# A change to a kernel

A Trainium2 kernel in Tile. Each change is traced through the code before it is run; then its result is given, and at the end why.

## The inputs

From the reference program:

~~~python
D_MODEL = 1024
BATCH = 1
SEQ = 512
DEPTH = 2
CHUNK = 64
Q_BLOCK = 128
N_A_LAYERS = DEPTH // 2
N_B_LAYERS = DEPTH - N_A_LAYERS
A_HEADS = 8
A_HEAD_DIM = D_MODEL // (2 * A_HEADS)
B_HEADS = 16
B_HEAD_DIM = D_MODEL // B_HEADS
LEFT_CHUNKS = 8
BAND_CHUNKS = LEFT_CHUNKS + 1
MAX_REL_DIST = 256
D_FF = -(-8 * D_MODEL // (3 * 256)) * 256
ROPE_THETA = 10000.0
LN_EPS = 1e-5
SUBLN_EPS = 1e-5
DEEPNORM_ALPHA = (2 * DEPTH) ** 0.25
DEEPNORM_BETA = (8 * DEPTH) ** -0.25
DEPTH_2 = 1
D_MIX = D_MODEL
D_A = D_MIX // 2
D_B = D_MIX - D_A
A_HEADS_2 = 4
A_BLOCK = 128
A_HEAD_DIM_2 = D_A // A_HEADS_2
B_HEADS_2 = 4
B_DK = D_B // 2
B_DV = D_B
B_HEAD_K = B_DK // B_HEADS_2
B_HEAD_V = B_DV // B_HEADS_2
B_GATE_RANK = 16
B_GATE_TAU = 16.0
D_FF_2 = 4 * D_MODEL
D_IN = 2 * D_A + 2 * B_DK + 2 * B_DV + B_GATE_RANK
EPS = 1e-6
_drawn_inputs = setup_inputs
def setup_inputs(seed=0):
    out = dict(first_inputs(seed))
    for name, value in second_inputs(seed + 1).items():
        if name != "x":
            out[name + "_2"] = value
    return out
def setup_inputs(seed=0):
    import zlib
    import numpy as np
    out = dict(_drawn_inputs(seed))
    spreads = {}
    factors = {'a_subln_g': 6.804,
     'b_rel_bias': 5.287,
     'gmlp_ln_g_2': 10.06,
     'gmlp_ln_b_2': 24.146,
     'gla_out_g_2': 2.927,
     'gmlp_bs_2': 3.905,
     'gmlp_out_g_2': 3.164}
    for name, (base, spread) in spreads.items():
        noise = np.random.default_rng([zlib.crc32(name.encode()), seed]).standard_normal(out[name].shape)
        drawn = base * np.exp(spread * noise) if base else spread * noise
        out[name] = __import__('jax').numpy.asarray(drawn.astype(out[name].dtype))
    for name, factor in factors.items():
        out[name] = (out[name] * factor).astype(out[name].dtype)
    return out
~~~

## The kernel

This version passes the check below. Parts that the changes do not touch are left out, as marked.

~~~python
import math
from contextlib import ExitStack
import numpy as np
import concourse.bass as bass
import concourse.tile as tile
from concourse import mybir
from concourse._compat import with_exitstack
F32 = mybir.dt.float32
F32R = mybir.dt.float32r
AF = mybir.ActivationFunctionType
OP = mybir.AluOpType
AX = mybir.AxisListType
PE, SP = mybir.EngineType.PE, mybir.EngineType.SP
PSUM = bass.MemoryType.PSUM
S, D = 512, 1024
NT = S // 128
KT = D // 128
FF, FF2 = 2816, 4096
ALPHA = 4 ** 0.25
LAMBDA_INIT = 0.8 - 0.6 * math.exp(-0.3 * 0)
NEG = float(np.finfo(np.float32).min)
EPS_LN, EPS_2 = 1e-5, 1e-6
A_ORDER = (0, 8, 1, 2, 3, 9, 4, 5, 10, 6, 7, 11)
B_ORDER = A_ORDER
A_RATE, B_RATE = (3.6, 28, 2.0), (2.0, 54, 1.25)
A_PRIO, B_PRIO = None, 40
DELAY = 3
BB = 2
WO2, AT = (4, 4, 0, 0), ((0, 4), (0, 4), (0, 2))
TAIL, SPARE = (6, 7), ((11, 12), (10, 11, 12, 14))
TWO, LENT2 = 12, {"a": (0, 0, 0, 0), "b": (0, 1, 0, 1)}
FAST, FAST1 = range(4, 22), range(4, 14)
def _rope():
    inv = np.float32(10000.0) ** (-np.arange(0, 64, 2, dtype=np.float32) / np.float32(64))
    ang = inv[:, None].astype(np.float32) * np.arange(S, dtype=np.float32)[None, :]
    c, s = np.cos(ang).astype(np.float32), np.sin(ang).astype(np.float32)
    return np.concatenate([c, c, c, c]), np.concatenate([-s, s, -s, s])
class Weights:
    def __init__(self, nc, raw, pairs, specs, units, lent, n_raw, n_pairs):
        self.nc, self.raw, self.pairs, self.specs, self.units, self.lent = nc, raw, pairs, specs, units, lent
        self.room, self.n_pairs, self.lender = [n_raw, 1, 3], n_pairs, [None, None]
        self.loaded, self.split, self.released = 0, 0, 0
        self.r, self.p, self.extra, self.added = {}, {}, set(), set()
    def load(self, parts=0):
        i = self.loaded
        src, (a, b), n, c = self.specs[i]
        place = self.lent.get(i, 0)
        t = self.lender[place - 1]() if place else self.raw.tile([128, 1024], F32, name="wraw")
        v = t[:, c:c + a * b].rearrange("p (a b) -> p a b", a=a)
        if n is not None:
            self.nc.gpsimd.memset(t[:, :a * b], 0.0)
            v = v[:, :, :n]
        self.r[i] = t
        self.loaded += 1
        self.room[place] -= 1
        if parts:
            part = lambda a, m: a[:, m * a.shape[1] // parts:(m + 1) * a.shape[1] // parts]
            return lambda m: self.nc.sync.dma_start(part(v, m), part(src, m))
        self.nc.sync.dma_start(v, src)
    def _used(self, i):
        self.room[self.lent.get(i, 0)] += 1
        return self.r.pop(i)
    def _source(self, i, part):
        while self.loaded <= i + (part not in (None, 0, "b0")):
            self.load()
        tt = self.nc.vector.tensor_tensor
        if part in ("a0", "b1"):
            (e0, e1), (o0, o1) = ((t[:, :512], t[:, 512:]) for t in (self.r[i + (part == "b1")], self.r[i + (part == "a0")]))
        if part == "a0":
            tt(o0, e1, e0, op=OP.subtract)
            tt(e1, o1, e1, op=OP.subtract)
            tt(o1, o1, o0, op=OP.subtract)
            return self._used(i + 1)[:, :], None
        if part == "a1":
            return self._used(i)[:, :], None
        if part == "b0":
            return self.r[i][:, :], None
        if part == "b1":
            tt(e1, e1, e0, op=OP.subtract)
            tt(e1, e1, o1, op=OP.subtract)
            tt(e0, o0, e1, op=OP.add)
            self._used(i)
            return self._used(i + 1)[:, :512], None
        if part is None:
            return self._used(i)[:, :], None
        if part == 0:
            return self.r[i][:, 512:], None
        if part == 1:
            return self.r[i + 1][:, :], None
        if part == 3:
            return self._used(i + 1)[:, :], None
        (a11, a12), (a21, a22) = ((t[:, :512], t[:, 512:]) for t in (self.r[i + 1], self.r[i]))
        tt(a22, a21, a22, op=OP.add)
        tt(a21, a11, a21, op=OP.subtract)
        def more():
            tt(a11, a22, a11, op=OP.subtract)
            tt(a12, a12, a11, op=OP.subtract)
        return self._used(i)[:, :], more
    def _split(self, pool, steps=1, name=None):
        i, part = self.units[self.split]
        t, between = self._source(i, part)
        (a, b) = (t.shape[1] // 128, 128) if part is not None else self.specs[i][1]
        if name:
            both = pool.tile([128, 2048], F32, name=name).bitcast(F32R)
            hi, lo = both[:, :1024], both[:, 1024:]
        else:
            hi = pool.tile([128, 1024], F32R, name="whi")
            lo = pool.tile([128, 1024], F32R, name="wlo")
        n = a * b // steps
        def step(steps):
            for s in steps:
                sl = slice(s * n, (s + 1) * n)
                self.nc.scalar.activation(hi[:, sl], t[:, sl], AF.Copy)
                if between:
                    between()
                if self.split in self.added:
                    self.nc.scalar.activation(lo[:, sl], t[:, sl], AF.Copy, scale=-1.0)
                    self.nc.gpsimd.dma_start(lo[:, sl], t[:, sl], accum_op=OP.add)
                    continue
                self.nc.vector.tensor_tensor(lo[:, sl], t[:, sl], hi[:, sl].bitcast(F32), op=OP.subtract)
        step(range((steps + 1) // 2))
        self.p[self.split] = tuple(w[:, :a * b].rearrange("p (a b) -> p a b", a=a) for w in (hi, lo))
        self.split += 1
        rest = lambda: step(range((steps + 1) // 2, steps))
        return rest
    def _loads(self):
        while self.loaded < len(self.specs) and self.room[self.lent.get(self.loaded, 0)]:
            self.load()
    def ahead(self, pool, n, name=None):
        for _ in range(n):
            self.extra.add(self.split)
            self._split(pool, name=name)
        self._loads()
    def fill(self, steps=0):
        if steps:
            return self._split(self.pairs, steps)
        while self.split < min(self.released + self.n_pairs + len(self.extra), len(self.units)):
            self._split(self.pairs)
        self._loads()
    def get(self, i):
        return self.p[i]
    def done(self, i):
        del self.p[i]
        assert i == self.released, (i, self.released)
        self.extra.discard(i)
        self.released += 1
        self.fill()
@with_exitstack
def body(ctx, tc, ins, out, stop=None, dbg=None):
    nc = tc.nc
    ts = lambda i: slice(i * 128, (i + 1) * 128)
    def bcast(src, n):
        return bass.AP(tensor=src.tensor, offset=src.offset, ap=[[0, 128], [1, n]])
    def cols(w, r0, nk, c0, n):
        ld = w.shape[-1]
        return bass.AP(tensor=w.tensor, offset=w.offset + r0 * ld + c0, ap=[[ld, 128], [128 * ld, nk], [1, n]])
    specs, units, lent, at = [], [], {}, {}
    def spec(key, w, r0, nk, c0, n, pad=None, unit=True):
        if unit:
            at[key] = len(units)
            units.append((len(specs), None))
        specs.append((cols(w, r0, nk, c0, n), (nk, pad or n), n if pad else None, 0))
    def spec_pair(key, w, c0, c1, fast):
        if fast:
            for part in range(4):
                at[key, part] = len(units)
                units.append((len(specs), part))
        for m, c in ((1, c1), (0, c0)) if fast else ((0, c0), (1, c1)):
            if fast and key[-1] >= 7 and len(specs) % 4 == 0:
                lent[len(specs)] = 1
            spec((key, "one", m), w, 0, 8, c, 128, unit=not fast)
    def rows(key, w, n):
        for k in range(n):
            spec((key, k), w, 128 * k, 1, 0, D)
    wqkv = ins["a_w_qkv"]
    for n in A_ORDER:
        if n < 8:
            for w in (0, 1) if n == 0 else (1, 0):
                spec(("aq" if w == 0 else "ak", n), wqkv, 0, 8, 1024 * w + 128 * n, 128)
        else:
            for s in range(2):
                spec(("av", n - 8, s), wqkv, 512 * s, 4, 2048 + 256 * (n - 8), 256)
    rows("awo", ins["a_w_o"], 8)
    def ffn_specs(l):
        w = ins["ffn_w_in"][l]
        for f in range(22):
            spec_pair(("f", l, f), w, 128 * f, FF + 128 * f, f in FAST)
        rows(("fo", l), ins["ffn_w_out"][l], 22)
    ffn_specs(0)
    wkv, wq = ins["kv_w"], ins["b_w_q"]
    for n in B_ORDER:
        if n < 8:
            for w in (0, 1) if n == 0 else (1, 0):
                spec(("bq" if w == 0 else "bk", n), wkv if w else wq, 0, 8, 128 * n, 128)
        else:
            for s in range(2):
                spec(("bv", n - 8, s), wkv, 512 * s, 4, 1024 + 256 * (n - 8), 256)
    rows("bwo", ins["b_w_o"], 8)
    ffn_specs(1)
    win = ins["w_in_2"]
    for n, c0 in (("zq", 1024), ("zk", 1280)):
        for f in range(2):
            spec((n, f), win, 0, 8, c0 + 128 * f, 128)
    spec("zlr", win, 0, 8, 2560, 16, 128)
    for n, c0 in (("zvb", 1536), ("zg", 2048), ("zv", 512), ("zu", 0)):
        for s in range(4):
            spec((n, s), win, 256 * s, 2, c0, 512)
    for k in (4, 5, 6, 7, 0, 1, 2, 3):
        spec(("wo2", k), ins["w_out_2"], 128 * k, 1, 0, D)
    for f in range(16):
        spec_pair(("f1", f), ins["w_ff1_2"], 256 * f, 256 * f + 128, f in FAST1)
    w, added = ins["w_ff2_2"], set()
    def spec_two(key, q, kind, transfer):
        for n in range(2):
            at[key, kind, q, n] = len(units)
            if n in transfer:
                added.add(len(units))
            units.append((len(specs), kind + str(n)))
        for odd in (0, 1) if kind == "a" else (1, 0):
            c = 512 if kind == "a" and odd else 0
            if LENT2[kind][(2 * q + odd) % 4]:
                lent[len(specs)] = 2
            specs.append((cols(w, 256 * q + 128 * odd, 1, c, 1024 - c), (1, 1024 - c), None, c))
    for q in range(TWO):
        spec_two("f2", q, "a", (0, 1) if q % 2 else (0,))
    second = []
    for q in range(TWO):
        second.append(("b", q))
        spec_two("f2", q, "b", (0,))
        if q % 3 == 2 and 2 * TWO + 2 * (q // 3) + 2 <= 28:
            for k in range(2 * TWO + 2 * (q // 3), 2 * TWO + 2 * (q // 3) + 2):
                second.append(("one", k))
                spec(("f2", k), w, 128 * k, 1, 0, D)
    tail_f2 = [k for k in range(2 * TWO, 32) if ("one", k) not in second]
    for k in tail_f2:
        spec(("f2", k), w, 128 * k, 1, 0, D)
    const = ctx.enter_context(tc.tile_pool(name="const", bufs=1))
    raw = ctx.enter_context(tc.tile_pool(name="raw", bufs=3))
    pairs = ctx.enter_context(tc.tile_pool(name="pairs", bufs=5))
    small = ctx.enter_context(tc.tile_pool(name="small", bufs=4))
    psum = ctx.enter_context(tc.tile_pool(name="psum", bufs=8, space=PSUM))
    dram = ctx.enter_context(tc.tile_pool(name="dram", bufs=1, space=bass.MemoryType.DRAM))
    ctx.enter_context(tc.manual_schedule(engines={SP}))
    ones = const.tile([128, 1], F32, name="ones")
    mhalf = const.tile([128, 8], F32, name="mhalf")
    x = [const.tile([128, D], F32, name=f"x{t}") for t in range(NT)]
    xh = const.tile([128, KT, S], F32R, name="xh")
    xl = const.tile([128, KT, S], F32R, name="xl")
    W = Weights(nc, raw, pairs, specs, units, lent, 3, 5)
    W.added = added
    def load_x(t):
        nc.sync.dma_start(x[t], ins["x"][0, ts(t), :])
    def half_x(t, c):
        sl = slice(512 * c, 512 * c + 512)
        nc.sync.dma_start(x[t][:, sl], ins["x"][0, ts(t), sl])
    half_x(0, 0)
    half_x(0, 1)
    first = W.load(2)
    first(0)
    half_x(1, 0)
    half_x(1, 1)
    first(1)
    W.load()
    load_x(2)
    load_x(3)
    W.load()
    ident = const.tile([128, 128], F32, name="ident")
    nc.gpsimd.memset(ident, 1.0)
    nc.gpsimd.affine_select(ident, ident, pattern=[[-1, 128]], compare_op=OP.is_equal, fill=0.0, base=0,
                            channel_multiplier=1)
    nc.vector.memset(ones, 1.0)
    nc.vector.memset(mhalf, -0.5)
    gb = const.tile([128, 2, D], F32, name="gb")
    def rsqrt(r, v, scale, eps):
        n = v.shape[-1]
        u = small.tile([128, 8], F32, name="rs_in")
        nc.vector.tensor_scalar(u[:, :n], v, scale, eps, op0=OP.mult, op1=OP.add)
        nc.gpsimd.tensor_tensor(r, u[:, :n], mhalf[:, :n], op=OP.pow)
    def passes(ps, lhs, rhs, first, last, lsel, rsel):
        for n, (a, b) in enumerate(((0, 0), (0, 1), (1, 0))):
            nc.tensor.matmul(ps, lhs[a][lsel], rhs[b][rsel], start=first and n == 0, stop=last and n == 2)
    def bank(*shape):
        return psum.tile([128, *(shape or (512,))], F32, name="ps")
    def load_gb(g, b=None):
        nc.sync.dma_start(gb[:, 0], bcast(g, D))
        if b is not None:
            nc.sync.dma_start(gb[:, 1], bcast(b, D))
    def transposed(t, y=None):
        y = x[t] if y is None else y
        for c in range(2):
            p = bank(4, 128)
            for k in range(4):
                nc.tensor.transpose(p[:, k, :], y[:, ts(4 * c + k)], ident)
            hi, lo = (w[:, 4 * c:4 * c + 4, ts(t)] for w in (xh, xl))
            nc.scalar.activation(hi, p, AF.Copy)
            nc.vector.tensor_tensor(lo, p, hi.bitcast(F32), op=OP.subtract)
    def layer_norm(t, banks):
        st = small.tile([128, 8], F32, name="ln_st")
        for c in range(2):
            y = x[t][:, c * 512:(c + 1) * 512]
            nc.vector.scalar_tensor_tensor(y, y, ALPHA, banks[c], op0=OP.mult, op1=OP.add, accum_out=st[:, c:c + 1])
        nc.vector.tensor_scalar(st[:, 2:3], st[:, 0:1], st[:, 1:2], -1.0 / D, op0=OP.add, op1=OP.mult)
        for c in range(2):
            y = x[t][:, c * 512:(c + 1) * 512]
            nc.scalar.activation(banks[c], y, AF.Square, bias=st[:, 2:3], accum_out=st[:, 3 + c:4 + c])
        for c in range(2):
            sl = slice(c * 512, (c + 1) * 512)
            y = x[t][:, sl]
            nc.vector.scalar_tensor_tensor(y, y, st[:, 2:3], gb[:, 0, sl], op0=OP.add, op1=OP.mult)
        nc.vector.tensor_scalar(st[:, 5:6], st[:, 3:4], st[:, 4:5], 1.0 / D, op0=OP.add, op1=OP.mult)
        rsqrt(st[:, 6:7], st[:, 5:6], 1.0, EPS_LN)
        for c in range(2):
            sl = slice(c * 512, (c + 1) * 512)
            y = x[t][:, sl]
            nc.vector.scalar_tensor_tensor(y, y, st[:, 6:7], gb[:, 1, sl], op0=OP.mult, op1=OP.add)
    todo = {}
    def later(slot, f, *a):
        todo.setdefault(slot, []).append((f, a))
    def run_slots(stream=(), rate=(0, 0, 0), prio=None):
        stream, spent, quota = list(stream), 0.0, 0.0
        for slot in range(max(todo) + 1):
            quota += rate[0] if slot < rate[1] else rate[2]
            units = []
            while stream and spent < quota:
                cost, f = stream.pop(0)
                spent += cost
                units.append(f)
            parts = todo.get(slot, [])
            for n in range(max(len(parts), len(units))):
                if n < len(parts):
                    f, a = parts[n]
                    with tc.high_priority(prio) if prio else ExitStack():
                        f(*a)
                if n < len(units):
                    units[n]()
        for _, f in stream:
            f()
        todo.clear()
    class Out:
        def __init__(self, key, order, operand):
            self.key, self.order, self.operand = key, list(order), operand
            self.banks, self.act, self.ran = {}, {}, set()
        def __call__(self, k, t, halves=(0, 1)):
            if t not in self.banks:
                self.banks[t] = [bank(), bank()]
            if k not in self.act:
                self.act[k] = self.operand(k)
            w = W.get(at[self.key, k])
            act = self.act[k]
            first, last = k == self.order[0], k == self.order[-1]
            for n, (a, b) in enumerate(((0, 0), (0, 1), (1, 0))):
                for c in halves:
                    nc.tensor.matmul(self.banks[t][c], act[a][:, ts(t)], w[b][:, 0, c * 512:(c + 1) * 512],
                                     start=first and n == 0, stop=last and n == 2,
                                     skip_group_check=self.order[0] < 0)
        def done(self, k):
            W.done(at[self.key, k])
    def out_phase(o, finish, after, tail, spare=None, last=None):
        head = [k for k in o.order[:-tail] if k >= 0 and k not in o.ran]
        for n, k in enumerate(head):
            if spare and n in spare[0]:
                spare[1]()
            for t in range(NT):
                o(k, t)
            o.done(k)
        for t in range(NT):
            if last and t == NT - 1:
                return last(o, o.order[-tail:])
            for n, k in enumerate(o.order[-tail:]):
                o(k, t)
                if t == NT - 1:
                    o.done(k)
                if t >= 2 and n == tail // 2 - 1:
                    after(t - 2)
            finish(t, o.banks[t])
    def two_parts(o, key, n_two, second, view, slots, tmp, z5):
        tt, order = nc.vector.tensor_tensor, [-1, *o.order]
        for t in range(NT):
            o.banks[t] = [bank(), bank()]
        o.order = order
        parts = {}
        def split(b, name, v):
            hi, lo = slots(b, name)
            nc.scalar.activation(hi, v, AF.Copy)
            tt(lo, v, hi.bitcast(F32), op=OP.subtract)
            parts[b, name] = hi, lo
        def blocks(b):
            v = view(b)
            return [v[:, :, tile, half] for half in range(2) for tile in range(2)]
        def first(b):
            (a11, a12, a21, a22), (s1, s2) = blocks(b), tmp
            tt(s1, a21, a22, op=OP.add)
            split(b, "S1", s1)
            tt(s2, s1, a11, op=OP.subtract)
            split(b, "S2", s2)
            split(b, "A11", a11)
            tt(a21, a11, a21, op=OP.subtract)
            split(b, "S3", a21)
            tt(a11, a12, s2, op=OP.subtract)
        def then(b):
            a11, a12, a21, a22 = blocks(b)
            split(b, "A12", a12)
            split(b, "S4", a11)
            split(b, "A22", a22)
        def product(unit, half, q, name, t0, c, begin):
            w, act = W.get(at[unit]), parts[q // 2, name]
            for m in range(2):
                for n, (i, j) in enumerate(((0, 0), (0, 1), (1, 0))):
                    nc.tensor.matmul(o.banks[t0 + m][c], act[i][:, q % 2, ts(m)], w[j][:, 4 * half:4 * half + 4],
                                     start=begin and n == 0, stop=False, skip_group_check=True)
        u = [t.rearrange("p a b -> p (a b)") for t in tmp]
        def part_a():
            first(0)
            for q in range(n_two):
                if q % 2 == 0 and q + 2 < n_two:
                    first(q // 2 + 1)
                product((key, "a", q, 0), 0, q, "S1", 0, 1, q == 0)
                product((key, "a", q, 0), 1, q, "S2", 2, 1, q == 0)
                W.done(at[key, "a", q, 0])
                product((key, "a", q, 1), 0, q, "A11", 0, 0, q == 0)
                if q == n_two - 1:
# ... lines 422 to 431 left out
        for m in range(2):
            tt(o.banks[2 + m][0], o.banks[2 + m][0], u[m], op=OP.add)
            tt(o.banks[2 + m][1], o.banks[2 + m][0], z5[:, m], op=OP.add)
        for kind, q in second:
            if kind == "one":
                for t in range(NT):
                    o(q, t)
                o.done(q)
                continue
            if q % 2 == 0 and q + 2 < n_two:
                then(q // 2 + 1)
            product((key, "b", q, 0), 0, q, "A12", 0, 0, False)
# ... lines 444 to 447 left out
    def out_units(o):
        ks = [(t, k) for t in range(2) for k in range(5)] + [(t, k) for k in (5, 6) for t in range(2)]
        return [(1.3, lambda k=k, t=t: o(k, t)) for t, k in ks]
# ... lines 451 to 465 left out
        def run(key, p, a, b):
            w = W.get(at[key])
            for k in range(KT):
                passes(p[:, a:b], w, (xh, xl), k == 0, k == KT - 1, (slice(None), k), (slice(None), k, slice(a, b)))
# ... lines 470 to 488 left out
    def pair_keys(key, fast):
        return [(key, "pair")] if fast else [(key, "one", m) for m in range(2)]
    class Blocks:
        def __init__(self, f, th, tl, z):
            self.f, self.t, self.n, self.z = f, (th, tl), 0, z
# ... lines 494 to 497 left out
            def whole(j, h):
                sl = (slice(None), slice(4 * j, 4 * j + 4), half[h])
                tt(f[j][:, :, half[h]], xh[sl].bitcast(F32), xl[sl].bitcast(F32), op=OP.add)
            def parts(j, h):
                hi, lo = (t[:, j, :, half[h]] for t in self.t)
                v = f[j][:, :, half[h]]
                nc.scalar.activation(hi, v, AF.Copy)
                tt(lo, v, hi.bitcast(F32), op=OP.subtract)
# ... lines 506 to 516 left out
            def product(part, h, dst, src, j, right):
                w = W.get(at[key, part])
                for k in range(4):
                    sel = (slice(None), 4 * j + k) if src[0] is xh else (slice(None), j, k)
                    passes(dst, w, src, k == 0, k == 3, (slice(None), 4 * h + k),
                           (*sel, slice(256 * right, 256 * right + 256)))
# ... lines 523 to 542 left out
    def part_project(key, state, part):
        if part == 0:
            state[key] = bank()
        p, w = state[key], W.get(at[key])
        for k in range(2 * part, 2 * part + 2):
            passes(p, w, (xh, xl), k == 0, k == KT - 1, (slice(None), k), (slice(None), k))
        if part == 3:
            W.done(at[key])
            return state.pop(key)
    def part_values(name, g, t, s, p):
        w = W.get(at[name, g, s])
        for k in range(4 * s, 4 * s + 4):
            passes(p, (xh, xl), w, k == 0, k == KT - 1, (slice(None), k, ts(t)), (slice(None), k % 4))
        if t == NT - 1:
            W.done(at[name, g, s])
    def projections(order, project, values):
        stream = []
        for n in order[1:]:
            if n < 8:
                stream += [(1.3, lambda n=n, w=w, c=c: project(n, w, c)) for w in (1, 0) for c in range(4)]
            else:
                stream += [(1.3, lambda g=n - 8, t=t, c=c: values(g, t, c)) for t in range(NT) for c in range(2)]
        return stream
    def stacked(pool, qk, j, which, p, hi, lo, scale=0.125, moved=True):
        if j not in qk:
            both = pool.tile([128, 4 * S], F32, name="qk").bitcast(F32R)
            qk[j] = [both[:, n * S:n * S + S] for n in range(4)]
            kl = pool.tile([128, 2 * S], F32, name="kl").bitcast(F32R)
            qk[j] += [kl[:, :S], kl[:, S:]]
        part, rows, sc = qk[j], (slice(0, 64), slice(64, 128)), scale if which == 0 else 1.0
        if which == 1 and moved:
            hi, lo = hi.bitcast(F32R), lo.bitcast(F32R)
            nc.scalar.activation(hi, p, AF.Copy)
# ... lines 576 to 589 left out
    def stacked_scores(p, part, m, i, N):
        yield lambda: nc.tensor.matmul(p[:, :N], part[m][:, ts(i)], part[2 + m][:, :N], start=True, stop=False)
        yield lambda: nc.tensor.matmul(p[:, :N], part[m][:, ts(i)], part[4 + m][:, :N], start=False, stop=True)
    def attention_a(es, oT, wo):
        pool = lambda name, bufs, **kw: es.enter_context(tc.tile_pool(name=name, bufs=bufs, **kw))
        persist, work = pool("a_const", 1), pool("a_work", 2)
        cs = persist.tile([128, 2, S], F32, name="cs")
        lp = persist.tile([128, 4, 64], F32, name="lp")
        cols_a = persist.tile([128, 128], F32, name="cols_a")
        gcol, lam = cols_a[:, 0:1], cols_a[:, 4:8]
        aT = tuple(persist.tile([128, 4, S], F32R, name=f"aT{q}") for q in "hl")
        def load_constants():
            nc.sync.dma_start(cs[:, 0], ins["rope_cos"])
            nc.sync.dma_start(cs[:, 1], ins["rope_sin"])
            nc.sync.dma_start(lp.rearrange("p a b -> p (a b)"), bcast(ins["a_lambda"], 256))
            nc.sync.dma_start(gcol, bass.AP(tensor=ins["a_subln_g"].tensor, offset=ins["a_subln_g"].offset,
                                            ap=[[1, 128], [1, 1]]))
        def constants():
            nc.vector.tensor_scalar(gcol, gcol, 1.0 - LAMBDA_INIT, None, op0=OP.mult)
            for m in range(2):
                nc.vector.tensor_tensor(lp[:, 2 * m], lp[:, 2 * m], lp[:, 2 * m + 1], op=OP.mult)
                nc.vector.tensor_reduce(lam[:, m:m + 1], lp[:, 2 * m], axis=AX.X, op=OP.add)
            nc.scalar.activation(lam[:, 0:2], lam[:, 0:2], AF.Exp)
            nc.vector.tensor_tensor(lam[:, 2:3], lam[:, 0:1], lam[:, 1:2], op=OP.subtract)
            nc.vector.tensor_scalar(lam[:, 3:4], lam[:, 2:3], LAMBDA_INIT, -1.0, op0=OP.add, op1=OP.mult)
            for a in aT:
                nc.vector.memset(a[:, 3, 256:384].bitcast(F32), 0.0)
        qk, V, state, late = {}, {}, {}, []
        def tick(n):
            for e in late:
                e[0] -= n
            while late and late[0][0] <= 0:
                _, f, a = late.pop(0)
                f(*a)
        def rope(h, which, p):
            qs = x[3][:, which * S:which * S + S]
            r = gb[:, 0, which * S:which * S + S]
            for g in range(4):
                nc.scalar.activation(qs[32 * g:32 * g + 32], p[32 * (g ^ 1):32 * (g ^ 1) + 32], AF.Copy)
            nc.vector.tensor_tensor(r, p, cs[:, 0], op=OP.mult)
            nc.vector.tensor_tensor(qs, qs, cs[:, 1], op=OP.mult)
            nc.vector.tensor_tensor(r, r, qs, op=OP.add)
            late.append([DELAY, rope_split, (h, which, r)])
        def rope_split(h, which, r):
            stacked(work, qk, h, which, r, x[3][:, which * S:which * S + S], r, moved=h > 0)
        def project(h, which, part):
            tick(1)
            p = part_project(("aq" if which == 0 else "ak", h), state, part)
            if p is not None:
                rope(h, which, p)
        def values(g, t, c):
            tick(1)
            if t == 0 and c == 0:
                v = work.tile([128, 4 * S], F32, name="v").bitcast(F32R).rearrange("p (q t e) -> p q t e", q=2, t=NT)
                V[g] = v[:, 0], v[:, 1]
            if t % 2 == 0 and c == 0:
                state["v"] = bank(2, 256)
            p = state["v"]
            part_values("av", g, t, c, p[:, t % 2])
            if t % 2 == 1 and c == 1:
                hi, lo = (v[:, t - 1:t + 1] for v in V[g])
                nc.scalar.activation(hi, p, AF.Copy)
                nc.vector.tensor_tensor(lo, p, hi.bitcast(F32), op=OP.subtract)
        soft, sums = {}, {}
        def scores(h, i, place):
            n = 128 * (i + 1)
            N = max(256, n)
            st = small.tile([128, 8], F32, name="a_st")
            e = x[(4 * h + place) % 3].rearrange("p (m k) -> p m k", m=2)
            ps = [bank(), bank()]
            if h not in sums:
                sums[h] = small.tile([128, NT], F32, name="a_s0")
# ... lines 662 to 676 left out
        def transposes(h, i):
            e = soft.pop((h, i))
            p = bank(4, 128)
            for j in range(i + 1):
                nc.tensor.transpose(p[:, j], e[:, 0, ts(j)], ident)
            hi, lo = (a[:, 0:i + 1, ts(i)] for a in aT)
            nc.scalar.activation(hi, p[:, :i + 1], AF.Copy)
            nc.vector.tensor_tensor(lo, p[:, :i + 1], hi.bitcast(F32), op=OP.subtract)
        o_, ss = {}, {}
        def values_product(h):
            p = bank()
            for j in range(NT):
                q0 = min(128 * j, 256)
                passes(p[:, q0:], V[h // 2], aT, j == 0, j == NT - 1,
                       (slice(None), j, slice(128 * (h % 2), 128 * (h % 2) + 128)),
                       (slice(None), j, slice(q0, S)))
            o = work.tile([128, S], F32, name="a_o")
            sq = gb[:, 1, :S]
            nc.scalar.activation(o, p, AF.Copy)
            nc.scalar.activation(sq, o, AF.Square)
            o_[h] = (o, sq)
        def norm_sums(h):
            p = bank()
            for i in range(NT):
                nc.tensor.matmul(p[:, i:i + 1], o_[h][1][:, ts(i)], ones, start=True, stop=True)
            r = small.tile([128, 4], F32, name="a_r")
            nc.vector.scalar_tensor_tensor(r, sums[h], EPS_LN, sums[h], op0=OP.mult, op1=OP.mult)
            nc.vector.scalar_tensor_tensor(r, p[:, 0:4], 1.0 / 128, r, op0=OP.mult, op1=OP.add)
            nc.gpsimd.tensor_tensor(r, r, mhalf[:, 0:4], op=OP.pow)
            ss[h] = r
        def norm_apply(h):
            p, o = bank(), o_[h][0]
            for i in range(NT):
                nc.tensor.transpose(p[:, ts(i)], ss[h][:, i:i + 1].to_broadcast([128, 128]), ident)
            nc.vector.scalar_tensor_tensor(o, p, gcol, o, op0=OP.mult, op1=OP.mult)
            hi, lo = (w[:, h] for w in oT)
            nc.scalar.activation(hi, o, AF.Copy)
            nc.vector.tensor_tensor(lo, o, hi.bitcast(F32), op=OP.subtract)
# ... lines 715 to 730 left out
        for h in range(8):
            for n, i in enumerate((3, 2, 1, 0)):
                later(4 * h + n, scores, h, i, n)
                if n == 0 and h:
                    later(4 * h + 2, values_product, h - 1)
                later(4 * h + n + 2, transposes, h, i)
# ... lines 737 to 743 left out
    def splitter(buffers, src):
        def operand(k):
            hi, lo = buffers(k)
            nc.scalar.activation(hi, src[k], AF.Copy)
            nc.vector.tensor_tensor(lo, src[k], hi.bitcast(F32), op=OP.subtract)
            return hi, lo
        return operand
    def side_steps(steps, n, each):
        side = {}
        for i, f in enumerate(steps):
            side.setdefault(n + i // each, []).append(f)
        return side
    def ffn(l, tails, finish, after):
        with tc.tile_pool(name="h", bufs=6) as hp:
            four = [hp.tile([128, 4 * S], F32, name="h4") for _ in range(6)]
            h = [t[:, n * S:n * S + S] for t in four for n in range(4)]
            with tc.tile_pool(name="blocks", bufs=1) as bp:
                tiles = [bp.tile([128, PAD + 8 * S], F32R, name=n)[:, PAD:] for n, PAD in (("th", 112), ("tl", 0))]
# ... lines 762 to 764 left out
                room = bp.tile([128, 2 * S], F32, name="room")
                W.lender[0] = lambda: room
                def evac(n, p):
                    f = n // 2
                    if n % 2 == 0:
                        nc.scalar.activation(h[f], p, AF.Silu)
                    else:
                        nc.vector.tensor_tensor(h[f], p, h[f], op=OP.mult)
                o = Out(("fo", l), range(22), splitter(lambda k: [t[:, k % 7 * S + 16:k % 7 * S + S + 16] for t in tiles], h))
                def first_parts():
                    for k in range(2):
                        o.act[k] = o.operand(k)
                def fast(n, key):
                    z = blocks(key, first_parts if n == 42 else None)
                    nc.scalar.activation(z[:, 0:2], z[:, 0:2], AF.Silu)
                    nc.vector.tensor_tensor(h[n // 2].rearrange("p (a b) -> p a b", a=2), z[:, 2:4], z[:, 0:2], op=OP.mult)
# ... lines 781 to 784 left out
    copies = dram.tile([16, 128, 640], F32, name="copies")
    def bias_rows():
        ext, edge = gb[0:16, 0, :385], gb[0:16, 1, :255]
        extd = dram.tile([16, 640], F32, name="extd")
        tab = ins["b_rel_bias"]
        nc.gpsimd.dma_start(ext, bass.AP(tensor=tab.tensor, offset=tab.offset, ap=[[513, 16], [1, 385]]))
        nc.vector.tensor_scalar(ext, ext, -1.0, None, op0=OP.mult)
        nc.vector.tensor_copy(edge, ext[:, 0:1].to_broadcast([16, 255]))
        nc.gpsimd.dma_start(extd[:, 255:640], ext)
        nc.gpsimd.dma_start(extd[:, 0:255], edge)
        for hd in range(16):
            nc.gpsimd.dma_start(copies[hd], bass.AP(tensor=extd.tensor, offset=extd.offset + 640 * hd,
                                                    ap=[[0, 128], [1, 640]]))
    def attention_b(es, oT, wo, tails):
        pool = lambda name, bufs, **kw: es.enter_context(tc.tile_pool(name=name, bufs=bufs, **kw))
        persist, work = pool("b_const", 1), pool("b_work", 2)
        aT = tuple(persist.tile([128, 4, S], F32R, name=f"aT{q}") for q in "hl")
# ... lines 802 to 804 left out
        low = persist.tile([128, S], F32, name="low")
        def load_bias(hd):
            t = work.tile([128, S], F32, name="bias", bufs=BB)
            nc.gpsimd.dma_start(t, bass.AP(tensor=copies.tensor, offset=copies.offset + 128 * 640 * hd + 127,
                                           ap=[[639, 128], [1, S]]))
            nc.gpsimd.memset(t[0:64, 448:512], -NEG)
            bias[hd] = t
        def split(j, which, p):
            stacked(work, qk, j, which, p, gb[:, 0, S:], low, -0.125, moved=j > 0)
        def project(j, which, part):
            p = part_project(("bq" if which == 0 else "bk", j), state, part)
            if p is not None:
                split(j, which, p)
        def values(g, t, c):
            if t == 0 and c == 0:
                V[g] = work.tile([128, 4 * S], F32, name="v").bitcast(F32R).rearrange("p (t h q e) -> p t h q e", t=NT, h=4, q=2)
            if t % 2 == 0 and c == 0:
                state["v"] = bank(2, 256)
            p = state["v"]
            part_values("bv", g, t, c, p[:, t % 2])
            if t % 2 == 1 and c == 1:
                for tt in range(2):
                    hi, lo = (V[g][:, t - 1 + tt, :, q] for q in range(2))
# ... lines 828 to 830 left out
        def scores(hd, i):
            j, m = hd // 2, hd % 2
            n = 128 * (i + 1)
            N = max(256, n)
            st = small.tile([128, 4], F32, name="b_st")
            e = gb[:, 1, S * i:S * i + S] if i < 2 else work.tile([128, S], F32, name="b_e")
# ... lines 837 to 845 left out
        def transposes(hd, i):
            e = soft.pop((hd, i))
            p = bank(4, 128)
            for j in range(i + 1):
                nc.tensor.transpose(p[:, j], e[:, ts(j)], ident)
            hi, lo = (a[:, 0:i + 1, ts(i)] for a in aT)
            nc.scalar.activation(hi, p[:, :i + 1], AF.Copy)
            nc.vector.tensor_tensor(lo, p[:, :i + 1], hi.bitcast(F32), op=OP.subtract)
        def values_product(hd):
            j, m = hd // 2, hd % 2
            p = bank()
            for kt in range(NT):
                q0 = min(128 * kt, 256)
                v = V[hd // 4][:, kt, hd % 4].rearrange("p q e -> p (q e)")
                for q in range(2):
                    nc.tensor.matmul(p[:, q0:], v, aT[q][:, kt, q0:], start=kt == 0 and q == 0,
                                     stop=kt == NT - 1 and q == 1)
            if m == 0:
                o_[j] = gb[:, 0, :S]
# ... lines 865 to 879 left out
        for hd in range(16):
            for n, i in enumerate((3, 2, 1, 0)):
                later(4 * hd + n, scores, hd, i)
                if n == 0 and hd:
                    later(4 * hd + 2, values_product, hd - 1)
                later(4 * hd + n + 2, transposes, hd, i)
# ... lines 886 to 892 left out
    def rms(dst, src, g, eps):
        st = small.tile([128, 8], F32, name="ln_st")
        nc.scalar.activation(dst, src, AF.Square, accum_out=st[:, 0:1])
        rsqrt(st[:, 1:2], st[:, 0:1], 1.0 / D, eps)
        nc.vector.scalar_tensor_tensor(dst, src, st[:, 1:2], g, op0=OP.mult, op1=OP.mult)
    def add_rms(t, banks, g, m):
        st = small.tile([128, 8], F32, name="ln_st")
        for c in range(2):
            nc.scalar.activation(m[:, c * 512:(c + 1) * 512], banks[c], AF.Square, accum_out=st[:, c:c + 1])
        nc.vector.tensor_tensor(st[:, 2:3], st[:, 0:1], st[:, 1:2], op=OP.add)
        rsqrt(st[:, 3:4], st[:, 2:3], 1.0 / D, EPS_2)
        for c in range(2):
            sl = slice(c * 512, (c + 1) * 512)
            nc.vector.scalar_tensor_tensor(m[:, sl], banks[c], st[:, 3:4], g[:, sl], op0=OP.mult, op1=OP.mult)
            nc.vector.tensor_tensor(x[t][:, sl], x[t][:, sl], m[:, sl], op=OP.add)
    def mixers(mb, tails):
        wt = es2.enter_context(tc.tile_pool(name="m_const", bufs=1))
        load = lambda t, src, n: nc.gpsimd.dma_start(t, bcast(src, n))
        glng, glnb, goutg, boutg = (wt.tile([128, 512], F32, name=n) for n in ("glng", "glnb", "goutg", "boutg"))
        cols_m = wt.tile([128, 128], F32, name="cols_m")
        bs, gbias = cols_m[:, 0:4], cols_m[:, 4:6]
        dec = cols_m[:, 8:24].rearrange("p (f c) -> p f c", f=2)
        wT = tuple(wt.tile([128, 4, 128], F32R, name=f"wT{q}") for q in "hl")
        mask = wt.tile([128, 128], mybir.dt.uint32, name="mask")
        gw = wt.tile([16, 256], F32, name="gw")
# ... lines 918 to 922 left out
        gp = g_es.enter_context(tc.tile_pool(name="gla", bufs=1))
        gw2 = g_es.enter_context(tc.tile_pool(name="gla_w", bufs=2))
        qe, ke, kd = (gp.tile([128, 2, S], F32, name=n) for n in ("qe", "ke", "kd"))
        vb = gp.tile([128, NT, 512], F32, name="vb")
        kdT = gp.tile([128, NT, 256], F32, name="kdT")
        zlrT = gp.tile([16, S], F32, name="zlrT")
        def evac(n, p):
            if n < 2:
                nc.scalar.activation(qe[:, n], p, AF.Copy, scale=0.125)
            elif n < 4:
                nc.scalar.activation(ke[:, n - 2], p, AF.Copy)
            else:
                nc.scalar.activation(zlrT, p[0:16], AF.Copy)
# ... lines 936 to 942 left out
        fm = gw2.tile([128, 128], F32, name="fm", bufs=1)
# ... lines 944 to 949 left out
        def group(n, s, evac):
            if s == 0:
                acc[n] = [bank() for _ in range(NT)]
            w = W.get(at[n, s])
            for t in range(NT):
                for kk in range(2):
                    k = 2 * s + kk
                    passes(acc[n][t], (xh, xl), w, k == 0, k == KT - 1, (slice(None), k, ts(t)), (slice(None), kk))
                if s == 3:
                    evac(t, acc[n][t])
            W.done(at[n, s])
        def evac_vb(t, p):
            nc.scalar.activation(vb[:, t], p, AF.Copy)
        group("zvb", 0, evac_vb)
        gate_es = ExitStack()
        tp = gate_es.enter_context(tc.tile_pool(name="gate", bufs=1))
        def gates():
            reset = tp.tile([128, 512], F32, name="reset")
            nc.vector.memset(reset, 1.0)
            nc.vector.memset(reset.rearrange("p (c k) -> p c k", k=64)[:, :, 0:1], 0.0)
            A, B, C, E, F = (tp.tile([128, 2, S], F32, name=f"gt{n}") for n in "ABCEF")
# ... lines 971 to 992 left out
        gp2 = g_es.enter_context(tc.tile_pool(name="gla2", bufs=1))
        sT = [gp2.tile([128, 2, 2, 128], F32, name=f"sT{t}") for t in range(NT)]
        states = gp2.tile([128, 8, 2, 128], F32, name="states")
        G = gp2.tile([128, NT, 512], F32, name="G")
        for t in range(NT):
            nc.vector.memset(sT[t], 0.0)
        def scores(t):
            for m in range(2):
                p = bank(2, 128)
                sl = slice(64 * m, 64 * m + 64)
                for f in range(2):
                    nc.tensor.matmul(p[:, f], ke[sl, f, ts(t)], qe[sl, f, ts(t)], start=True, stop=True)
                nc.vector.copy_predicated(sT[t][:, m], mask[:, None, :].to_broadcast([128, 2, 128]), p)
        def keys(t2):
            p = bank(2, 2, 128)
            for a in range(2):
                for f in range(2):
                    nc.tensor.transpose(p[:, a, f], kd[:, f, ts(2 * t2 + a)], ident)
            nc.scalar.activation(kdT[:, 2 * t2:2 * t2 + 2], p.rearrange("p a f k -> p a (f k)"), AF.Copy)
# ... lines 1012 to 1028 left out
        def outputs(t):
            b = gw2.tile([128, 2, 2, 128], F32, name="bt")
            st = small.tile([128, 8], F32, name="g_st")
# ... lines 1032 to 1049 left out
        def mix_transposed(t, src, dst, k0):
            p = bank(4, 128)
            for k in range(4):
                nc.tensor.transpose(p[:, k], src[:, ts(k)], ident)
            hi, lo = (w[:, k0:k0 + 4, ts(t)] for w in dst)
            nc.scalar.activation(hi, p, AF.Copy)
            nc.vector.tensor_tensor(lo, p, hi.bitcast(F32), op=OP.subtract)
        def evac_g(t, p):
            nc.scalar.activation(G[:, t], p, AF.Silu)
            nc.vector.tensor_tensor(G[:, t], G[:, t], boutg, op=OP.mult)
        M = {}
        def open_gmlp():
            g_es.close()
            mp = es2.enter_context(tc.tile_pool(name="gmlp", bufs=1))
            M["w"] = es2.enter_context(tc.tile_pool(name="gmlp_w", bufs=2))
            for n in ("u", "mx"):
                M[n] = mp.tile([128, NT, 512], F32, name="gm_" + n)
            M["v"] = tuple(mp.tile([128, NT * 512], F32, name=f"gm_v{q}").bitcast(F32R)
                           .rearrange("p (t e) -> p t e", t=NT) for q in "hl")
            M["pairs"] = es2.enter_context(tc.tile_pool(name="pairs_w", bufs=1))
            M["pool"] = mp
        def spatial_weights():
            ws = M["w"].tile([128, 4, 128], F32, name="ws", bufs=1)
            nc.gpsimd.dma_start(ws, bass.AP(tensor=ins["gmlp_ws_2"].tensor, offset=ins["gmlp_ws_2"].offset,
                                            ap=[[128, 128], [128 * 128, 4], [1, 128]]))
            p = bank(4, 128)
            for h in range(4):
                nc.tensor.transpose(p[:, h], ws[:, h], ident)
            nc.vector.memset(p[64:128, :, 0:64], 0.0)
            nc.scalar.activation(wT[0], p, AF.Copy)
            nc.vector.tensor_tensor(wT[1], p, wT[0].bitcast(F32), op=OP.subtract)
        def evac_v(t, p):
            v = M["w"].tile([128, 512], F32, name="gv")
            st = small.tile([128, 6], F32, name="gv_st")
            mv = small.tile([128, 8], F32, name="ln_st")
# ... lines 1085 to 1093 left out
        def spatial(h):
            p = bank(4, 128)
            passes(p, wT, M["v"], True, True, (slice(None), h), (slice(None), slice(None), ts(h)))
            nc.scalar.activation(M["mx"][:, :, ts(h)], p, AF.Identity, bias=bs[:, h:h + 1])
        gm = {}
        def evac_u(t, p):
            u, a = M["u"][:, t], M["mx"][:, t]
            nc.scalar.activation(u, p, AF.Gelu_apprx_tanh)
            nc.vector.tensor_tensor(a, u, a, op=OP.mult)
            st = small.tile([128, 8], F32, name="ln_st")
            nc.scalar.activation(u, a, AF.Square, accum_out=st[:, 0:1])
            rsqrt(st[:, 1:2], st[:, 0:1], 1.0 / 512, EPS_2)
            nc.vector.scalar_tensor_tensor(a, a, st[:, 1:2], goutg, op0=OP.mult, op1=OP.mult)
            gm[t] = a
        for g, (n, ev) in enumerate((("zvb", evac_vb), ("zg", evac_g), ("zv", evac_v), ("zu", evac_u))):
            for s in range(4):
                if g or s:
                    later(4 * g + s, group, n, s, ev)
        later(4, keys, 0)
# ... lines 1113 to 1117 left out
        for slot, f, t in ((8, outputs, 0), (8, outputs, 1), (9, tr, 0), (9, outputs, 2), (10, tr, 1), (10, outputs, 3),
                           (11, tr, 2), (11, tr, 3)):
# ... lines 1120 to 1128 left out
        def operand(k):
            return tuple(w[:, k - 4] for w in mb) if k >= 4 else (xh[:, k], xl[:, k])
# ... lines 1131 to 1138 left out
    def dump():
        for t in range(NT):
            nc.sync.dma_start(out[0, ts(t), :], x[t])
    def mixer_layer(l, attention, key, *a):
        with tc.tile_pool(name="oT", bufs=1) as op:
            oT = tuple(op.tile([128, 8, S], F32R, name=f"oT{q}") for q in "hl")
            o = Out(key, range(8), lambda k: tuple(w[:, k] for w in oT))
            with ExitStack() as es:
                attention(es, oT, o, *a)
                load_gb(ins["ln_g"][l, 0], ins["ln_b"][l, 0])
                if l == 0:
                    for t in range(NT):
                        load_x(t)
                out_rest(o, layer_norm, transposed, (7, 7, 0, 0), *AT[l])
    T = transposed
# ... lines 1154 to 1164 left out
    yp = ctx.enter_context(tc.tile_pool(name="y", bufs=2))
    es2 = ctx.enter_context(ExitStack())
    g3 = es2.enter_context(tc.tile_pool(name="g3", bufs=1)).tile([128, D], F32, name="g3")
    def finish_f1(t, banks):
        layer_norm(t, banks)
        ys[t] = yp.tile([128, D], F32, name="y")
        rms(ys[t], x[t], g3, EPS_2)
# ... lines 1172 to 1177 left out
    mb = tuple(es2.enter_context(tc.tile_pool(name="mb" + q, bufs=1)).tile([128, 4, S], F32R, name="mb" + q)
# ... lines 1179 to 1181 left out
    def finish_mix(t, banks):
        ys[t] = yp.tile([128, D], F32, name="y")
        add_rms(t, banks, gb[:, 0], ys[t])
        rms(ys[t], x[t], gb[:, 1], EPS_2)
# ... lines 1186 to 1191 left out
    hp = es3.enter_context(tc.tile_pool(name="h2", bufs=1))
    h = hp.tile([128, 28, S], F32, name="h2")
    parts = [h, None]
    at_h = lambda n, m=1: parts[n // 28][:, n % 28:n % 28 + m]
    def evac_f1(n, p):
        t = at_h(n)[:, 0]
        nc.scalar.activation(t, p, AF.Relu)
        nc.vector.tensor_tensor(t, t, t, op=OP.mult)
    def fast_f1(n, key):
        z, to = blocks(key), at_h(n, 2).rearrange("p n (a b) -> p (n a) b", a=2)
        nc.scalar.activation(to, z[:, 0:4], AF.Relu)
        nc.scalar.activation(to, to, AF.Square)
    f1 = lambda a, b: [k for f in range(a, b) for k in pair_keys(("f1", f), f in FAST1)]
    with tc.tile_pool(name="blocks2", bufs=1) as bp:
        th, tl = (bp.tile([128, PAD + 8 * S], F32R, name=n)[:, PAD:].rearrange("p (j k s) -> p j k s", j=2, k=4)
                  for n, PAD in (("th2", 112), ("tl2", 0)))
        room = []
        def lender():
            if not room:
                room.append(yp.tile([128, D], F32, name="y"))
            return room[0]
        lend2 = []
        def lender_f2():
            n = len(lend2)
            lend2.append(yp.tile([128, D], F32, name="y") if n < 2 else gb[:, 1] if n == 2 else lend2[n - 3])
            return lend2[n]
        W.lender = [lender, lender_f2]
        blocks = Blocks([h[:, 14:18], h[:, 18:22]], th, tl, lambda: yp.tile([128, D], F32, name="y"))
        in_tiles(f1(0, 14), evac_f1, 5,
                 [[], [lambda: after_mix(2)], [], [], [lambda: after_mix(3)]], fast_f1, side_steps(blocks.steps(), 0, 2))
    hp3 = es3.enter_context(tc.tile_pool(name="h3", bufs=1))
    parts[1] = hp3.tile([128, 4, S], F32, name="h3")
    in_tiles(f1(14, 16), lambda n, p: evac_f1(n + 28, p))
    hs = es3.enter_context(tc.tile_pool(name="hs2", bufs=4))
    tmp, z5 = (hp3.tile([128, 2, 512], F32, name=n) for n in ("sums", "z5"))
    nc.sync.dma_start(gb[:, 0], bcast(ins["post_ff_g_2"], D))
    def finish_ff(t, banks):
        add_rms(t, banks, gb[:, 0], yp.tile([128, D], F32, name="y"))
        nc.scalar.dma_start(out[0, ts(t), :], x[t])
    def last_tile(o, ks):
        t, st = NT - 1, small.tile([128, 8], F32, name="ln_st")
        y, sq = (yp.tile([128, D], F32, name="y") for _ in range(2))
# ... lines 1234 to 1251 left out
    o = Out("f2", [*(k for kind, k in second if kind == "one"), *tail_f2],
            splitter(lambda k: [hs.tile([128, S], F32R, name="s" + n) for n in "hl"], [at_h(k)[:, 0] for k in range(32)]))
    halves = lambda t: t.rearrange("p (q s) -> p q s", q=2)
    turn = []
    def slots(b, name):
        if b == 0 and name in ("A11", "S1", "S2", "S3"):
            return [halves(hs.tile([128, S], F32R, name="s" + n)) for n in "hl"]
        turn.append(name)
        return [halves(t[:, len(turn) % 8]) for t in (xh, xl)]
    two_parts(o, "f2", TWO, second, lambda b: h[:, 4 * b:4 * b + 4].rearrange("p (q e) (f s) -> p q e f s", q=2, f=2), slots,
              [halves(tmp[:, n]) for n in range(2)], z5)
    o.ran.update(k for kind, k in second if kind == "one")
    out_phase(o, finish_ff, lambda t: None, 4, last=last_tile)
_INS = ["x", "a_w_qkv", "a_lambda", "a_subln_g", "a_w_o", "kv_w", "b_w_q", "b_rel_bias", "b_w_o", "ln_g", "ln_b",
# ... lines 1266 to 1268 left out
def kernel(**inputs):
# ... lines 1270 to 1275 left out
    ins = {n: nc.dram_tensor("in_" + n, a.shape, mybir.dt.from_np(a.dtype), kind="ExternalInput").ap()
           for n, a in arrays.items()}
    out = nc.dram_tensor("out_0", (1, S, D), F32, kind="ExternalOutput").ap()
# ... lines 1279 to 1283 left out
~~~

## The check

Each version is built for the chip and then run in the instruction-level simulator with its race detector on. The run must end, and the outputs must be finite and agree with the reference within bounds. A version can fail by a data race, a semaphore race, a deadlock, NaN or inf, wrong values, a read of memory that it has not written, or a refusal by the build. The simulator fills memory that was never written with NaN and refuses most reads of bytes that still belong to an earlier tile. Tile gives a tile its slot at its first write; tiles of one tag take their slots in the order in which the code first writes them, while other ready work may be reordered; a deadlock over slots is found when the kernel is built.

## Change 1, to the kernel above

~~~diff
--- before.py
+++ after.py
@@ -28,7 +28,7 @@
 BB = 2
 WO2, AT = (4, 4, 0, 0), ((0, 4), (0, 4), (0, 2))
 TAIL, SPARE = (6, 7), ((11, 12), (10, 11, 12, 14))
-TWO, LENT2 = 12, {"a": (0, 0, 0, 0), "b": (0, 1, 0, 1)}
+TWO, LENT2 = 12, {"a": (0, 1, 0, 1), "b": (0, 1, 0, 1)}
 FAST, FAST1 = range(4, 22), range(4, 14)
 def _rope():
     inv = np.float32(10000.0) ** (-np.arange(0, 64, 2, dtype=np.float32) / np.float32(64))
@@ -218,7 +218,7 @@
             units.append((len(specs), kind + str(n)))
         for odd in (0, 1) if kind == "a" else (1, 0):
             c = 512 if kind == "a" and odd else 0
-            if LENT2[kind][(2 * q + odd) % 4]:
+            if LENT2[kind][(2 * q + odd) % 4] and (kind == "b" or q > 1):
                 lent[len(specs)] = 2
             specs.append((cols(w, 256 * q + 128 * odd, 1, c, 1024 - c), (1, 1024 - c), None, c))
     for q in range(TWO):
~~~

### Trace

1. Hunk 1 sets `LENT2["a"]` to `(0, 1, 0, 1)`. `(2 * q + odd) % 4` is 1 or 3 only when odd is 1, so the odd spec of each kind-a pair becomes a loan. Hunk 2 limits this for kind a to `q > 1`, giving ten loans (q = 2..11) from place 2. It touches `lent`, `room[2]` (starts at 3), `lender_f2`, tag "y" of `yp` (bufs=2), `gb[:, 1]`, and the raw slots. No semaphore or PSUM line changes.

2. Buffers. Loan 0 (a, q=2) and loan 1 (q=3) are new "y" tiles; loan 2 (q=4) is `gb[:, 1]`; loan 3 (q=5) returns `lend2[0]`. The last a loan is 9 (q=11, `lend2[0]`'s buffer). Kind b then has loans 10..21, where it used to start at 0. Could loan n overwrite loan n-3 while it is live? `_loads` needs `self.room[...]` nonzero, and room rises only in `_used`. Loans are consumed in order: a0 does `self._used(i + 1)`, the loan; b1 does `self._used(i)`, also the loan. With at most three outstanding, n-3 has been consumed in program order. `_source` can force a load past room, but only of the spec needed now, when every earlier loan is already used.

3. Bytes. The odd a spec has c = 512 and width 512, so `t[:, c:c + a * b]` fills columns 512..1023 of a 1024-column buffer; "y" and `gb[:, 1]` both have 1024. In a0, o is `r[i+1]`: `tt(o0, e1, e0)` writes columns 0..511 before `tt(o1, o1, o0)` reads them. All 1024 columns are written before the split reads `[:, :]`. `t.shape[1] // 128` is 8. No stale column is read.

4. When is loan 0 taken? Number from X = the first spec of f1 block 14: X..X+3 are blocks 14 and 15, X+4, X+5 are q=0, X+6, X+7 are q=1, X+8 is q=2 even (raw), X+9 is the loan. X+8 needs one of three raw slots. After unit (q=0, a0) is split, X+4, X+6, X+7 still hold all three. Only the split of (q=0, a1) frees X+4. That is the sixth unit from block 14, so `released + n_pairs` with n_pairs = 5 asks for one release of block 14. That `done` belongs to the second `in_tiles`, f1(14, 16).

5. Question: can loan 0 collide with the fast blocks' use of tag "y"? `Blocks(..., lambda: yp.tile(...))` and `room[0]` serve only blocks 4..13, in the earlier `in_tiles`. By step 4 loan 0 is traced after it, provided no extra split happens in the left-out lines of `in_tiles`; those are not visible. `ys[2]` and `ys[3]` belong to `after_mix`, also in the earlier call. The loan's DMA then waits for the old tile's last reader, which depends only on earlier weights. The guard q > 1 matters: q = 0 or 1 would have been loaded while blocks still ran.

6. Later "y" allocations are in `finish_ff` and `last_tile`, called from `out_phase` after `two_parts` and all loans. `two_parts` receives `tmp` and `z5`, from `hp3`, so its printed interface takes no "y" tile. Between loans 0 and 1 and the end, both slots stay with the loans and nobody printed asks for a third.

7. `gb[:, 1]` is now written at q=4 of part a. Its last printed reader is `rms(ys[t], x[t], gb[:, 1], EPS_2)` in `finish_mix`, traced long before. The only later printed `gb` load targets `gb[:, 0]`, a disjoint range that `finish_ff` reads.

8. Odd q have both a units in `added`: `nc.gpsimd.dma_start(lo, t, accum_op=OP.add)` now reads a loan. The accumulating DMA and the next load are on different queues (GpSimd and SP), so the next `nc.sync.dma_start` into that buffer needs the completion wait. The buffer is the same tile object (or the same `gb` range), and Tile records the access and emits that wait. The source stays SBUF fp32, and accumulation remains on the GpSimd queue.

9. SP is manually ordered: might an earlier load block one needed sooner? A load of loan n waits for consumption of loan n-3, whose split needs pair slots freed by products of earlier units, whose specs precede it on SP. Raw: the q=3 even load X+10 comes after a further raw release. At the a-to-b change, b q=0 takes a loan first and then raw; b0 needs only i, b1 waits for i+1. No cycle forms. The `assert i == self.released` order of units is untouched.

10. Space is unchanged: no new tile, and two "y" slots as before. Lines 422 to 431 and 444 to 447 are left out; the diff does not alter them.

11. Weighing: the riskiest new access is loan 0's write into a "y" slot while fast blocks still rotate there. The count of three raw slots and five pairs, with `q > 1`, puts it after them. Reuse is closed by `room[2]` = 3 against a cycle of three. No fault was found; a pass is forecast, with a remaining risk of slot deadlock in unseen lines.

Verdict before the run: it passes the check (chance of passing: 87 in 100).

### Result

The version passed the check. It also gave the right result on a Trainium2 chip.

## Why change 1 passed

A near version deadlocked:

~~~text
DeadlockException: Deadlock detected!
Tile y_15357 (needed by I-15358, InstDMACopy from kernel.py::59) is waiting for a slot of tag 'y' (without tag= or offset=, a tile's tag is its name) of pool 'y' (bufs=2); all of that tag's slots are held by y_14266, y_15330.
Tile sh_16292 (needed by I-16294, InstActivation from kernel.py::747) is waiting for a slot of tag 'sh' (without tag= or offset=, a tile's tag is its name) of pool 'hs2' (bufs=4); all of that tag's slots are held by sh_15618, sh_15623, sh_15627, sh_15632.
[cut]
~~~

From that version to this one:

~~~diff
--- before.py
+++ after.py
@@ -29,5 +29,5 @@
 WO2, AT = (4, 4, 0, 0), ((0, 4), (0, 4), (0, 2))
 TAIL, SPARE = (6, 7), ((11, 12), (10, 11, 12, 14))
-TWO, LENT2 = 12, {"a": (1, 0, 1, 0), "b": (1, 0, 1, 0)}
+TWO, LENT2 = 12, {"a": (0, 1, 0, 1), "b": (0, 1, 0, 1)}
 FAST, FAST1 = range(4, 22), range(4, 14)
 def _rope():
@@ -219,5 +219,5 @@
         for odd in (0, 1) if kind == "a" else (1, 0):
             c = 512 if kind == "a" and odd else 0
-            if LENT2[kind][(2 * q + odd) % 4]:
+            if LENT2[kind][(2 * q + odd) % 4] and (kind == "b" or q > 1):
                 lent[len(specs)] = 2
             specs.append((cols(w, 256 * q + 128 * odd, 1, c, 1024 - c), (1, 1024 - c), None, c))
~~~

The weak place is tag `y` of pool `y` (bufs=2). The fast blocks take it through `lambda: yp.tile(...)` and `room.append(yp.tile(...))`; `lender_f2` takes both slots from it, and reuse through `lend2[n - 3]` keeps them busy.

The deciding code is `and (kind == "b" or q > 1)`, with the odd position lent. Let X be the first spec of block 14. The first loan is X+9, behind raw spec X+8. With three raw slots, X+8 needs X+4 used, which happens at the split of unit (q=0, a1), sixth from block 14. With five pairs and no extra splits, that needs one release of block 14, after the fast blocks.

In the near version the first two loans are X+4 and X+6, and every later even position is lent too. X+4 can load once X is split, with all four parts of block 13 unreleased; X+6 once X+1 is split, with three unreleased. The message shows that timing failing: `y_15357`, needed by the DMA copy in `load`, waits with both slots held by `y_14266` and `y_15330`. Which request made each holder is not named; likely earlier block or loan tiles. The `sh` wait is likely downstream, since its products need the stalled weights. The full cycle is cut. The slot rule comes from the message and the stated Tile behaviour.

The trace in hindsight. Step 5 decided it, with step 4's count: the first loan follows the fast blocks, and `q > 1` keeps q = 0 and 1 out. The count recomputes. It rests on no extra `ahead` splits in the left-out `in_tiles`, as step 5 admits; the pass settles that doubt for this build.

Step 8 ties the loan reads to the wrong units. Odd q do have both a units in `added`, but only a0 returns the loan (`self._used(i + 1)`); a1 returns the raw spec `self._used(i)`. Even q also add a0, so all ten lent a specs are read this way, not only those of odd q. Its ordering conclusion survives.

Step 9's "No cycle forms" leaned on unseen lines; the pass supports it.

To carry over. When prefetched loads borrow slots of a tag that an earlier phase still uses, count from raw slots and pair lookahead which release lets the first borrowed load be issued, and check that it falls after that phase's last use of them.
